# Rewrite of the dense feed-forward phase: 512-column tiles, normalisation of the next tile interleaved with the current one, and a streamed residual

A Trainium2 kernel in raw Bass for eight cores, reviewed for correctness before it was run.

## The reference

~~~python
import math
import jax, jax.numpy as jnp
from jax import lax
import numpy as np
D_MODEL = 1024
BATCH = 8
SEQ = 4096
DEPTH = 4
CHUNK = 64
N_MIXERS = 2
SSM_GROUP = 16
SSM_GROUPS = D_MODEL // SSM_GROUP
SSM_STATE = 64
DT_MIN = 1e-3
DT_MAX = 1e-1
POOL_WINDOWS = (2, 4, 8, 16)
POOL_GROUP = D_MODEL // len(POOL_WINDOWS)
D_FF = ((8 * D_MODEL // 3 + 127) // 128) * 128
N_EXPERTS = 8
TOP_K = 2
D_FF_EXPERT = 7 * D_MODEL // 2
N_EVEN = (DEPTH + 1) // 2
N_ODD = DEPTH // 2
EPS = 1e-6
kernel_name = 'hybrid_s5_pool_moe_adaln'
def _rmsnorm(x, g):
    xf = x.astype(jnp.float32)
    y = xf * lax.rsqrt(jnp.mean(xf * xf, axis=-1, keepdims=True) + EPS)
    return (y * g.astype(jnp.float32)).astype(x.dtype)
def _modulate(h, shift, scale):
    return h * (1 + scale[:, None, :]) + shift[:, None, :]
def _scan_combine(e1, e2):
    a1r, a1i, b1r, b1i = e1
    a2r, a2i, b2r, b2i = e2
    return (a2r * a1r - a2i * a1i,
            a2r * a1i + a2i * a1r,
            a2r * b1r - a2i * b1i + b2r,
            a2r * b1i + a2i * b1r + b2i)
def _s5_mixer(h, w_in, log_dt, lam_re, lam_im, b_re, b_im, c_re, c_im, d_skip, w_glu, w_out):
    f32 = jnp.float32
    bsz, seq, _ = h.shape
    n_chunks = seq // CHUNK
    u = (h @ w_in).astype(f32).reshape(bsz, n_chunks, CHUNK, SSM_GROUPS, SSM_GROUP)
    dt = jnp.exp(log_dt.astype(f32))[:, None]
    lr = lam_re.astype(f32)
    li = lam_im.astype(f32)
    mag = jnp.exp(lr * dt)
    a_re = mag * jnp.cos(li * dt)
    a_im = mag * jnp.sin(li * dt)
    den = lr * lr + li * li
    nr = a_re - 1
    coef_re = (nr * lr + a_im * li) / den
    coef_im = (a_im * lr - nr * li) / den
    br = b_re.astype(f32)
    bi = b_im.astype(f32)
    bbar_re = coef_re[..., None] * br - coef_im[..., None] * bi
    bbar_im = coef_re[..., None] * bi + coef_im[..., None] * br
    steps = jnp.arange(1, CHUNK + 1, dtype=f32)[:, None, None]
    pmag = jnp.exp(lr * dt * steps)
    pow_re = pmag * jnp.cos(li * dt * steps)
    pow_im = pmag * jnp.sin(li * dt * steps)
    cr = c_re.astype(f32)
    ci = c_im.astype(f32)
    dd = d_skip.astype(f32)
    def chunk_step(carry, u_c):
        s_re, s_im = carry
        bu_re = jnp.einsum('bkgh,gph->bkgp', u_c, bbar_re)
        bu_im = jnp.einsum('bkgh,gph->bkgp', u_c, bbar_im)
        ar = jnp.broadcast_to(a_re, bu_re.shape)
        ai = jnp.broadcast_to(a_im, bu_re.shape)
        _, _, x_re, x_im = lax.associative_scan(_scan_combine, (ar, ai, bu_re, bu_im), axis=1)
        x_re = x_re + pow_re * s_re[:, None] - pow_im * s_im[:, None]
        x_im = x_im + pow_re * s_im[:, None] + pow_im * s_re[:, None]
        y_c = (jnp.einsum('bkgp,ghp->bkgh', x_re, cr)
               - jnp.einsum('bkgp,ghp->bkgh', x_im, ci)
               + dd * u_c)
        return (x_re[:, -1], x_im[:, -1]), y_c
    init = (jnp.zeros((bsz, SSM_GROUPS, SSM_STATE), f32),
            jnp.zeros((bsz, SSM_GROUPS, SSM_STATE), f32))
    _, ys = lax.scan(chunk_step, init, jnp.moveaxis(u, 1, 0))
    y = jnp.moveaxis(ys, 0, 1).reshape(bsz, seq, D_MODEL)
    z = jax.nn.gelu(y)
    z = z * jax.nn.sigmoid(z @ w_glu.astype(f32))
    return z.astype(h.dtype) @ w_out
def _pool_mixer(h, w_in, w_mix, scale, w_out):
    f32 = jnp.float32
    bsz, seq, _ = h.shape
    u = (h @ w_in).astype(f32)
    cs = jnp.cumsum(u, axis=1)
    t = jnp.arange(1, seq + 1, dtype=f32)[:, None]
    outs = []
    for g, w in enumerate(POOL_WINDOWS):
        sl = slice(g * POOL_GROUP, (g + 1) * POOL_GROUP)
        csg = cs[..., sl]
        lagged = jnp.pad(csg, ((0, 0), (w, 0), (0, 0)))[:, :seq]
        mean = (csg - lagged) / jnp.minimum(t, w)
        outs.append((mean - u[..., sl]) @ w_mix[g].astype(f32))
    z = jnp.concatenate(outs, axis=-1) * scale.astype(f32)
    return z.astype(h.dtype) @ w_out
def _swiglu(h, w1, w3, w2):
    return (jax.nn.silu(h @ w1) * (h @ w3)) @ w2
def _moe(h, router_w, router_b, w1, w3, w2):
    f32 = jnp.float32
    bsz, seq, d = h.shape
    tok = h.reshape(bsz * seq, d)
    logits = (tok @ router_w).astype(f32) + router_b.astype(f32)
    top_v, top_i = lax.top_k(logits, TOP_K)
    gates = jax.nn.softmax(top_v, axis=-1)
    weight = jnp.sum(jax.nn.one_hot(top_i, N_EXPERTS, dtype=f32) * gates[..., None], axis=1)
    out = jnp.zeros((bsz * seq, d), f32)
    for e in range(N_EXPERTS):
        out = out + weight[:, e:e + 1] * _swiglu(tok, w1[e], w3[e], w2[e]).astype(f32)
    return out.astype(h.dtype).reshape(bsz, seq, d)
def setup_inputs(seed: int = 0) -> dict:
    key = jax.random.key(seed)
    ks = jax.random.split(key, 29)
    f32 = jnp.float32
    D = D_MODEL
    G, P, H = SSM_GROUPS, SSM_STATE, SSM_GROUP
    def nrm(k, shape, s):
        return jax.random.normal(k, shape, f32) * s
    n_idx = jnp.arange(P, dtype=f32)
    return {
        'x': nrm(ks[0], (BATCH, SEQ, D), 1.0),
        'c': nrm(ks[1], (BATCH, D), 1.0),
        'ada_w': nrm(ks[2], (DEPTH, D, 6 * D), 0.5 * D ** -0.5),
        'ada_b': nrm(ks[3], (DEPTH, 6 * D), 0.02),
        'norm_g': 1.0 + nrm(ks[4], (DEPTH, 2, D), 0.02),
        'ssm_in': nrm(ks[5], (N_EVEN, D, D), D ** -0.5),
        'ssm_log_dt': jax.random.uniform(ks[6], (N_EVEN, G), f32, math.log(DT_MIN), math.log(DT_MAX)),
        'ssm_lam_re': -0.5 + nrm(ks[7], (N_EVEN, G, P), 0.01),
        'ssm_lam_im': math.pi * n_idx + nrm(ks[8], (N_EVEN, G, P), 0.01),
        'ssm_b_re': nrm(ks[9], (N_EVEN, G, P, H), (2 * H) ** -0.5),
        'ssm_b_im': nrm(ks[10], (N_EVEN, G, P, H), (2 * H) ** -0.5),
        'ssm_c_re': nrm(ks[11], (N_EVEN, G, H, P), (2 * P) ** -0.5),
        'ssm_c_im': nrm(ks[12], (N_EVEN, G, H, P), (2 * P) ** -0.5),
        'ssm_d': nrm(ks[13], (N_EVEN, G, H), 1.0),
        'ssm_glu': nrm(ks[14], (N_EVEN, D, D), D ** -0.5),
        'ssm_out': nrm(ks[15], (N_EVEN, D, D), D ** -0.5),
        'pool_in': nrm(ks[16], (N_ODD, D, D), D ** -0.5),
        'pool_mix': nrm(ks[17], (N_ODD, len(POOL_WINDOWS), POOL_GROUP, POOL_GROUP), POOL_GROUP ** -0.5),
        'pool_scale': 1.0 + nrm(ks[18], (N_ODD, D), 0.1),
        'pool_out': nrm(ks[19], (N_ODD, D, D), D ** -0.5),
        'ffn_w1': nrm(ks[20], (N_EVEN, D, D_FF), D ** -0.5),
        'ffn_w3': nrm(ks[21], (N_EVEN, D, D_FF), D ** -0.5),
        'ffn_w2': nrm(ks[22], (N_EVEN, D_FF, D), D_FF ** -0.5),
        'router_w': nrm(ks[23], (N_ODD, D, N_EXPERTS), D ** -0.5),
        'router_b': nrm(ks[24], (N_ODD, N_EXPERTS), 0.01),
        'moe_w1': nrm(ks[25], (N_ODD, N_EXPERTS, D, D_FF_EXPERT), D ** -0.5),
        'moe_w3': nrm(ks[26], (N_ODD, N_EXPERTS, D, D_FF_EXPERT), D ** -0.5),
        'moe_w2': nrm(ks[27], (N_ODD, N_EXPERTS, D_FF_EXPERT, D), D_FF_EXPERT ** -0.5),
        'final_g': 1.0 + nrm(ks[28], (D,), 0.02),
    }
def reference(x, c, ada_w, ada_b, norm_g, ssm_in, ssm_log_dt, ssm_lam_re, ssm_lam_im,
              ssm_b_re, ssm_b_im, ssm_c_re, ssm_c_im, ssm_d, ssm_glu, ssm_out,
              pool_in, pool_mix, pool_scale, pool_out, ffn_w1, ffn_w3, ffn_w2,
              router_w, router_b, moe_w1, moe_w3, moe_w2, final_g):
    cond = jax.nn.silu(c)
    for i in range(DEPTH):
        j = i // 2
        mod = cond @ ada_w[i] + ada_b[i]
        sh1, sc1, g1, sh2, sc2, g2 = jnp.split(mod, 6, axis=-1)
        h = _modulate(_rmsnorm(x, norm_g[i, 0]), sh1, sc1)
        if i % N_MIXERS == 0:
            y = _s5_mixer(h, ssm_in[j], ssm_log_dt[j], ssm_lam_re[j], ssm_lam_im[j],
                          ssm_b_re[j], ssm_b_im[j], ssm_c_re[j], ssm_c_im[j], ssm_d[j],
                          ssm_glu[j], ssm_out[j])
        else:
            y = _pool_mixer(h, pool_in[j], pool_mix[j], pool_scale[j], pool_out[j])
        x = x + g1[:, None, :] * y
        h = _modulate(_rmsnorm(x, norm_g[i, 1]), sh2, sc2)
        if i % 2 == 0:
            y = _swiglu(h, ffn_w1[j], ffn_w3[j], ffn_w2[j])
        else:
            y = _moe(h, router_w[j], router_b[j], moe_w1[j], moe_w3[j], moe_w2[j])
        x = x + g2[:, None, :] * y
    return _rmsnorm(x, final_g)
~~~

## The kernel before

This version passed the check below.

Parts that the change does not touch are left out, as marked.

~~~python
import itertools
import math
import numpy as np
from contextlib import ExitStack
import concourse.bass as bass
import concourse.mybir as mybir
from concourse.bass_utils import run_bass_kernel_spmd
F32 = mybir.dt.float32
BF16 = mybir.dt.bfloat16
I32 = mybir.dt.int32
ALU = mybir.AluOpType
AF = mybir.ActivationFunctionType
D = 1024
SEQ = 4096
NB = 8
KC = 8
DEPTH = 4
DFF = 2816
NFC = DFF // 128
NE = 8
DFE = 3584
NBLK = (SEQ * 2 + NE * 511) // 512
EPS = 1e-6
MAG = 12582912.0
TWO_PI = 2.0 * math.pi
ENGS = ("pe", "dve", "act", "pool", "sp")
SAME_ENGINE_SYNC = True
DMA_RING = 8
SEM_CHUNK = 24000
class _Op:
    __slots__ = ("eng", "fn", "deps", "dma", "idx", "qidx", "waits")
class Prog:
# ... lines 33 to 39 left out
    def op(self, eng, fn, reads=(), writes=(), dma=False):
# ... lines 41 to 72 left out
        return oid
    def barrier(self):
        lasts = {}
        dma_recent = {}
# ... lines 77 to 96 left out
    def emit(self, stack):
# ... lines 98 to 104 left out
        for i, o in enumerate(ops):
            E = o.eng
# ... lines 107 to 110 left out
            for j in sorted(o.deps):
# ... lines 112 to 121 left out
                else:
                    F = d.eng
# ... lines 124 to 156 left out
        for e in ENGS:
            k = (nsig[e] + SEM_CHUNK - 1) // SEM_CHUNK
            eng_sems[e] = [stack.enter_context(nc.semaphore(f"s_{e}_{c}")) for c in range(k)]
        ring = {}
        for e in ENGS:
            if self.dma_count[e] > 0:
                ring[e] = [stack.enter_context(nc.semaphore(f"r_{e}_{c}")) for c in range(DMA_RING)]
# ... lines 164 to 175 left out
        def emit_engine(e, h):
            for i, o in enumerate(ops):
# ... lines 178 to 191 left out
                if o.dma:
                    ins.then_inc(ring[e][o.qidx % DMA_RING], 16)
                elif i in sig:
                    sn = sig[i]
                    ins.then_inc(eng_sems[e][sn // SEM_CHUNK], 1)
            if self.dma_count[e] > 0:
                for pj in dma_ids[e][-DMA_RING:]:
# ... lines 199 to 230 left out
class Ctx:
    pass
def mm_acc(e, out, pairs):
    n = len(pairs)
    ins = None
    for i, (l, r) in enumerate(pairs):
        ins = e.matmul(out, lhsT=l, rhs=r, start=(i == 0), stop=(i == n - 1))
    return ins
def norm_mod(P, C, xt, xkey, h, hkey, gs, sh, bufs, tag, ncols, ps, pskey, h32=None, tmptag=None):
    sqb, tmp, rs = bufs
    if tmptag is None:
# ... lines 242 to 248 left out
    for k in range(KC):
# ... lines 250 to 258 left out
        else:
            P.op("act", lambda e, k=k: e.activation(out=h[:, k, :], in_=tmp[:, k, :], func=AF.Identity,
                                                    bias=sh[:, k:k + 1], scale=1.0),
                 reads=[(tmptag, "tmp", k)], writes=[(hkey, k)])
def frac_round(P, eng, out, in_, tmp, rkeys, wkeys, tkey):
    P.op(eng, lambda e: e.tensor_scalar(out=tmp, in0=in_, scalar1=MAG, scalar2=None, op0=ALU.add),
         reads=rkeys, writes=[tkey])
# ... lines 266 to 269 left out
def xview(ap):
    return ap.rearrange("(kc p) t -> p kc t", p=128)
def adaln_group(P, C, layer, gq, awb, key, psm):
    src = C.d_adaw[layer].rearrange("(kc p) n -> p kc n", p=128)[:, :, gq * 512:(gq + 1) * 512]
    P.op("pool", lambda e: e.dma_start(out=awb, in_=src), writes=[key], dma=True)
# ... lines 275 to 282 left out
    P.op("pe", f, reads=[key, "cndb"], writes=[("psm", layer)])
def adaln_finish(P, C, layer, psm):
    i = layer
    P.op("dve", lambda e: e.tensor_tensor(out=C.mod[:, i * 48:(i + 1) * 48], in0=psm[:, 0:48], in1=C.adab[:, i * 48:(i + 1) * 48], op=ALU.add),
# ... lines 287 to 309 left out
def load_w_sq(P, C, dst, src, key):
    v = src.rearrange("(kc p) n -> p kc n", p=128)
    N = v.shape[2]
# ... lines 313 to 318 left out
def phase_s5(P, C, A, li, src, dst, sid, did):
    nc = C.nc
    j = li // 2
    T = 512
    NT = SEQ // T
# ... lines 324 to 330 left out
    nCiT = A.bf16(32, 128)
    kw_in = load_w_sq(P, C, w_in, C.d_ssm_in[j], "w_in")
    kw_glu = load_w_sq(P, C, w_glu, C.d_ssm_glu[j], "w_glu")
    kw_out = load_w_sq(P, C, w_out, C.d_ssm_out[j], "w_out")
    RHO = A.f32(32)
    THF = A.f32(32)
    BASE = A.f32(32, 8)
    ST_R = A.f32(32)
    ST_I = A.f32(32)
# ... lines 340 to 345 left out
    P.op("dve", lambda e: e.memset(ST_I, 0.0), writes=["ST_I"])
    P.op("act", lambda e: e.activation(out=t32[0], in_=pq[:, 2, :], func=AF.Exp), reads=["pq"], writes=["t32_0"])
    P.op("dve", lambda e: e.tensor_tensor(out=t32[1], in0=pq[:, 0, :], in1=t32[0], op=ALU.mult),
         reads=["pq", "t32_0"], writes=["t32_1"])
    P.op("act", lambda e: e.activation(out=RHO, in_=t32[1], func=AF.Exp), reads=["t32_1"], writes=["RHO"])
    P.op("dve", lambda e: e.tensor_tensor(out=t32[1], in0=pq[:, 1, :], in1=t32[0], op=ALU.mult),
         reads=["pq", "t32_0", "RHO"], writes=["t32_1"])
# ... lines 353 to 357 left out
    frac_round(P, "dve", t32[1], t32[0], t32[2], ["t32_0"], ["t32_1"], "t32_2")
    for tt in range(NT):
        P.op("dve", lambda e, tt=tt: e.tensor_scalar(out=t32[0], in0=t32[1], scalar1=float(tt), scalar2=None, op0=ALU.mult),
             reads=["t32_1"], writes=["t32_0"])
        frac_round(P, "dve", BASE[:, :, tt], t32[0], t32[2], ["t32_0"], [("BASE", tt)], "t32_2")
    CH = 1024
# ... lines 364 to 368 left out
    NQC = CH // 128
    for cc in range(4096 // CH):
# ... lines 371 to 379 left out
        lr, lim, ldt = rowp
        P.op("act", lambda e: e.activation(out=w[0], in_=ldt, func=AF.Exp), reads=["rowp2"], writes=["w0"])
        P.op("dve", lambda e: e.tensor_tensor(out=w[1], in0=lr, in1=w[0], op=ALU.mult), reads=["rowp0", "w0"], writes=["w1"])
        P.op("act", lambda e: e.activation(out=w[2], in_=w[1], func=AF.Exp), reads=["w1"], writes=["w2"])
        P.op("dve", lambda e: e.tensor_tensor(out=w[3], in0=lim, in1=w[0], op=ALU.mult), reads=["rowp1", "w0"], writes=["w3"])
        P.op("dve", lambda e: e.tensor_scalar(out=w[3], in0=w[3], scalar1=1.0 / TWO_PI, scalar2=None, op0=ALU.mult),
             reads=["w3"], writes=["w3"])
        frac_round(P, "dve", w[4], w[3], w[5], ["w3"], ["w4"], "w5")
        P.op("act", lambda e: e.activation(out=w[5], in_=w[4], func=AF.Sin, scale=TWO_PI), reads=["w4"], writes=["w5"])
        P.op("act", lambda e: e.activation(out=w[6], in_=w[4], func=AF.Abs), reads=["w4"], writes=["w6"])
        P.op("act", lambda e: e.activation(out=w[6], in_=w[6], func=AF.Sin, scale=-TWO_PI, bias=C.halfpi_col),
             reads=["w6"], writes=["w6"])
        P.op("dve", lambda e: e.tensor_tensor(out=w[6], in0=w[6], in1=w[2], op=ALU.mult), reads=["w6", "w2"], writes=["w6"])
        P.op("dve", lambda e: e.tensor_tensor(out=w[5], in0=w[5], in1=w[2], op=ALU.mult), reads=["w5", "w2"], writes=["w5"])
        P.op("dve", lambda e: e.tensor_scalar(out=w[6], in0=w[6], scalar1=-1.0, scalar2=None, op0=ALU.add), reads=["w6"], writes=["w6"])
        P.op("dve", lambda e: e.tensor_tensor(out=w[7], in0=lr, in1=lr, op=ALU.mult), reads=["rowp0"], writes=["w7"])
        P.op("dve", lambda e: e.tensor_tensor(out=w[8], in0=lim, in1=lim, op=ALU.mult), reads=["rowp1"], writes=["w8"])
        P.op("dve", lambda e: e.tensor_tensor(out=w[7], in0=w[7], in1=w[8], op=ALU.add), reads=["w7", "w8"], writes=["w7"])
        P.op("dve", lambda e: e.reciprocal(out=w[7], in_=w[7]), reads=["w7"], writes=["w7"])
        P.op("dve", lambda e: e.tensor_tensor(out=w[8], in0=w[6], in1=lr, op=ALU.mult), reads=["w6", "rowp0"], writes=["w8"])
        P.op("dve", lambda e: e.tensor_tensor(out=w[9], in0=w[5], in1=lim, op=ALU.mult), reads=["w5", "rowp1"], writes=["w9"])
# ... lines 401 to 410 left out
        civ = nCiT[:, q0:q0 + NQC, :].rearrange("p a b -> p (a b)")
        P.op("dve", lambda e: e.tensor_tensor(out=w[1], in0=w[8], in1=bt[0], op=ALU.mult), reads=["w8", "bt0"], writes=["w1"])
        P.op("dve", lambda e: e.tensor_tensor(out=w[2], in0=w[9], in1=bt[1], op=ALU.mult), reads=["w9", "bt1"], writes=["w2"])
        P.op("dve", lambda e, brv=brv: e.tensor_tensor(out=brv, in0=w[1], in1=w[2], op=ALU.subtract),
             reads=["w1", "w2"], writes=[("BrT", cc)])
        P.op("dve", lambda e: e.tensor_tensor(out=w[1], in0=w[8], in1=bt[1], op=ALU.mult), reads=["w8", "bt1", ("BrT", cc)], writes=["w1"])
        P.op("dve", lambda e: e.tensor_tensor(out=w[2], in0=w[9], in1=bt[0], op=ALU.mult), reads=["w9", "bt0", ("BrT", cc)], writes=["w2"])
        P.op("dve", lambda e, biv=biv: e.tensor_tensor(out=biv, in0=w[1], in1=w[2], op=ALU.add),
             reads=["w1", "w2"], writes=[("BiT", cc)])
        P.op("act", lambda e, crv=crv: e.copy(out=crv, in_=ct[0]), reads=["ct0"], writes=[("CrT", cc)])
        P.op("act", lambda e, civ=civ: e.mul(out=civ, in_=ct[1], mul=-1.0), reads=["ct1"], writes=[("nCiT", cc)])
    P.barrier()
    A.o = mark
    xt = A.f32(KC, T)
    tmp = A.f32(KC, T)
    sqb = A.bf16(KC, T)
    rs = A.f32(T)
    h = A.bf16(KC, T)
    u = A.bf16(KC, T)
    zb = A.bf16(KC, T)
    z2b = A.bf16(KC, T)
    y32 = tmp
    NPB = 2
    G = [A.f32(T) for _ in range(NPB)]
    FS = [A.f32(T) for _ in range(NPB)]
    COS = [A.f32(T) for _ in range(NPB)]
    SIN = [A.f32(T) for _ in range(NPB)]
    wr = [A.f32(T) for _ in range(NPB)]
    wi = [A.f32(T) for _ in range(NPB)]
    xr = [A.bf16(T) for _ in range(NPB)]
    xi = [A.bf16(T) for _ in range(NPB)]
    RAB = A.f32(T)
# ... lines 443 to 447 left out
    p2 = A.f32(T)
    sg = A.f32(T)
    PS = C.PS
    gs = C.gs[:, li, 0, :]
    sh = C.mod[:, li * 48 + 0: li * 48 + 8]
    g1 = C.mod[:, li * 48 + 16: li * 48 + 24]
    sv = xview(src)
    dv = xview(dst)
    NQ = 32
    def stage_a(t, q):
        b = q % NPB
        P.op("act", lambda e: e.activation(out=G[b], in_=C.tloc, func=AF.Identity, scale=THF[:, q:q + 1], bias=BASE[:, q, t:t + 1]),
             reads=[], writes=[("G", b)])
        P.op("act", lambda e: e.activation(out=RAB, in_=G[b], func=AF.Identity, bias=C.magp_col, scale=1.0),
             reads=[("G", b)], writes=[("RAB",)])
        P.op("act", lambda e: e.activation(out=RAB, in_=RAB, func=AF.Identity, bias=C.magn_col, scale=1.0),
             reads=[("RAB",)], writes=[("RAB",)])
        P.op("dve", lambda e: e.tensor_tensor(out=FS[b], in0=G[b], in1=RAB, op=ALU.subtract),
             reads=[("G", b), ("RAB",)], writes=[("FS", b)])
        P.op("act", lambda e: e.activation(out=SIN[b], in_=FS[b], func=AF.Sin, scale=TWO_PI), reads=[("FS", b)], writes=[("SIN", b)])
        P.op("act", lambda e: e.activation(out=COS[b], in_=FS[b], func=AF.Abs), reads=[("FS", b)], writes=[("COS", b)])
        P.op("act", lambda e: e.activation(out=COS[b], in_=COS[b], func=AF.Sin, scale=-TWO_PI, bias=C.halfpi_col),
             reads=[("COS", b)], writes=[("COS", b)])
    def stage_bproj(q):
# ... lines 472 to 474 left out
        pi_ = pr + 1
        P.op("pe", lambda e: e.matmul(PS[pr], lhsT=BrT[:, q, :], rhs=u[:, dc, :], start=True, stop=True),
             reads=[("u", dc)], writes=[("ps", pr)])
        P.op("pe", lambda e: e.matmul(PS[pi_], lhsT=BiT[:, q, :], rhs=u[:, dc, :], start=True, stop=True),
             reads=[("u", dc)], writes=[("ps", pi_)])
    def stage_scan(q):
# ... lines 481 to 494 left out
    def stage_rot(q):
        b = q % NPB
        P.op("pool", lambda e: e.tensor_copy(out=ST_R[:, q:q + 1], in_=wr[b][:, T - 1:T]), reads=[("wr", b)], writes=[("ST_R", q)])
        P.op("pool", lambda e: e.tensor_copy(out=ST_I[:, q:q + 1], in_=wi[b][:, T - 1:T]), reads=[("wi", b)], writes=[("ST_I", q)])
        P.op("pool", lambda e: e.tensor_tensor(out=p1, in0=wr[b], in1=COS[b], op=ALU.mult), reads=[("wr", b), ("COS", b)], writes=[("p1",)])
        P.op("pool", lambda e: e.tensor_tensor(out=p2, in0=wi[b], in1=SIN[b], op=ALU.mult), reads=[("wi", b), ("SIN", b)], writes=[("p2",)])
        P.op("pool", lambda e: e.tensor_tensor(out=xr[b], in0=p1, in1=p2, op=ALU.subtract), reads=[("p1",), ("p2",)], writes=[("xr", b)])
        P.op("pool", lambda e: e.tensor_tensor(out=p1, in0=wr[b], in1=SIN[b], op=ALU.mult), reads=[("wr", b), ("SIN", b), ("xr", b)], writes=[("p1",)])
        P.op("pool", lambda e: e.tensor_tensor(out=p2, in0=wi[b], in1=COS[b], op=ALU.mult), reads=[("wi", b), ("COS", b), ("xr", b)], writes=[("p2",)])
        P.op("pool", lambda e: e.tensor_tensor(out=xi[b], in0=p1, in1=p2, op=ALU.add), reads=[("p1",), ("p2",)], writes=[("xi", b)])
    def stage_cproj(q):
        b = q % NPB
        dc = q // 4
        qq = q % 4
        P.op("pe", lambda e: e.matmul(PS[3], lhsT=CrT[:, q, :], rhs=xr[b], start=(qq == 0), stop=False),
             reads=[("xr", b)], writes=[("ps", 3)])
        P.op("pe", lambda e: e.matmul(PS[3], lhsT=nCiT[:, q, :], rhs=xi[b], start=False, stop=(qq == 3)),
             reads=[("xi", b)], writes=[("ps", 3)])
        if qq == 3:
            P.op("dve", lambda e: e.scalar_tensor_tensor(out=y32[:, dc, :], in0=u[:, dc, :], scalar=Dt[:, dc:dc + 1], in1=PS[3],
                                                         op0=ALU.mult, op1=ALU.add),
                 reads=[("ps", 3), ("u", dc)], writes=[("y32", dc)])
            P.op("act", lambda e: e.activation(out=zb[:, dc, :], in_=y32[:, dc, :], func=AF.Gelu_apprx_tanh),
                 reads=[("y32", dc)], writes=[("zb", dc)])
    def head(t):
        P.op("sp", lambda e: e.dma_start(out=xt, in_=sv[:, :, t * T:(t + 1) * T]), reads=[(sid, t)], writes=["xt"], dma=True)
        stage_a(t, 0)
        norm_mod(P, C, xt, "xt", h, "h", gs, sh, (sqb, tmp, rs), "nm", T, PS[0], "ps0")
        for m in range(KC):
            pb = 1 + (m % 2)
            P.op("pe", lambda e, m=m, pb=pb: mm_acc(e, PS[pb], [(w_in[:, k, m * 128:(m + 1) * 128], h[:, k, :]) for k in range(KC)]),
                 reads=[("h", k) for k in range(KC)], writes=[("ps", pb)])
            P.op("act", lambda e, m=m, pb=pb: e.copy(out=u[:, m, :], in_=PS[pb]), reads=[("ps", pb)], writes=[("u", m)])
    def glu_piece(m):
        pb = 1 + (m % 2)
        P.op("pe", lambda e: mm_acc(e, PS[pb], [(w_glu[:, k, m * 128:(m + 1) * 128], zb[:, k, :]) for k in range(KC)]),
             reads=[("zb", k) for k in range(KC)], writes=[("ps", pb)])
        P.op("act", lambda e: e.activation(out=sg, in_=PS[pb], func=AF.Sigmoid), reads=[("ps", pb)], writes=["sg"])
        P.op("dve", lambda e: e.tensor_tensor(out=z2b[:, m, :], in0=zb[:, m, :], in1=sg, op=ALU.mult),
             reads=["sg", ("zb", m)], writes=[("z2b", m)])
    def out_piece(m):
        pb = 1 + (m % 2)
        P.op("pe", lambda e: mm_acc(e, PS[pb], [(w_out[:, k, m * 128:(m + 1) * 128], z2b[:, k, :]) for k in range(KC)]),
             reads=[("z2b", k) for k in range(KC)], writes=[("ps", pb)])
        P.op("dve", lambda e: e.scalar_tensor_tensor(out=xt[:, m, :], in0=PS[pb], scalar=g1[:, m:m + 1], in1=xt[:, m, :],
                                                     op0=ALU.mult, op1=ALU.add),
             reads=[("ps", pb), "xt"], writes=["xt"])
    def tail_piece(t, i, reload):
        if i == 0 and reload:
            P.op("sp", lambda e: e.dma_start(out=xt, in_=sv[:, :, t * T:(t + 1) * T]), reads=[(sid, t)], writes=["xt"], dma=True)
        if i < 3:
            for m in range(3 * i, min(KC, 3 * i + 3)):
                glu_piece(m)
        elif i < 11:
            out_piece(i - 3)
            if i == 10:
                P.op("sp", lambda e: e.dma_start(out=dv[:, :, t * T:(t + 1) * T], in_=xt), reads=["xt"], writes=[(did, t)], dma=True)
    def core(t, extra=None):
        stage_bproj(0)
        for q in range(NQ):
            if q + 1 < NQ:
                stage_a(t, q + 1)
                stage_bproj(q + 1)
            stage_scan(q)
            stage_rot(q)
            if q >= 1:
                stage_cproj(q - 1)
            if extra is not None and q < 11:
                extra(q)
        stage_cproj(NQ - 1)
    head(0)
    core(0)
    for t in range(1, NT):
        head(t)
        core(t, extra=lambda i, tt=t - 1: tail_piece(tt, i, True))
    for i in range(11):
        tail_piece(NT - 1, i, True)
    P.barrier()
def phase_ffn(P, C, A, li, src, dst, sid, did):
    j = li // 2
    T = 256
    NT = SEQ // T
    A.reset()
    w1 = A.bf16(KC, DFF)
    w3 = A.bf16(KC, DFF)
    w2 = A.bf16(NFC, D)
    load_w_sq(P, C, w1, C.d_ffn_w1[j], "w1")
    load_w_sq(P, C, w3, C.d_ffn_w3[j], "w3")
    v2 = C.d_ffn_w2[j].rearrange("(fc p) n -> p fc n", p=128)
    for f0 in range(0, NFC, 4):
        f1 = min(NFC, f0 + 4)
        P.op("pool", lambda e, f0=f0, f1=f1: e.dma_start(out=w2[:, f0:f1, :], in_=v2[:, f0:f1, :]), writes=[("w2", f0)], dma=True)
    P.barrier()
    xt = [A.f32(KC, T) for _ in range(2)]
    sqb = [A.bf16(KC, T) for _ in range(2)]
    rs = [A.f32(T) for _ in range(2)]
    h = [A.bf16(KC, T) for _ in range(2)]
    tmp = A.f32(KC, T)
    a = A.bf16(NFC, T)
    sg = [A.f32(T) for _ in range(2)]
    awb = A.bf16(KC, 512)
    PS = C.PS
    gs = C.gs[:, li, 1, :]
    sh = C.mod[:, li * 48 + 24: li * 48 + 32]
    g2 = C.mod[:, li * 48 + 40: li * 48 + 48]
    sv = xview(src)
    dv = xview(dst)
    nxt = li + 1
    for t in range(NT):
        bb = t % 2
        xk = ("xt", bb)
        hk = ("h", bb)
        P.op("sp", lambda e, t=t, bb=bb: e.dma_start(out=xt[bb], in_=sv[:, :, t * T:(t + 1) * T]), reads=[(sid, t)], writes=[xk], dma=True)
        norm_mod(P, C, xt[bb], xk, h[bb], hk, gs, sh, (sqb[bb], tmp, rs[bb]), ("nm", bb), T, PS[0], "ps0", tmptag="nmT")
        if nxt < DEPTH and t < 12:
            adaln_group(P, C, nxt, t, awb, "awb", PS[7])
            if t == 11:
                adaln_finish(P, C, nxt, PS[7])
        for fc in range(NFC):
            pg = 1 + 2 * (fc % 2)
            pu = pg + 1
            b = fc % 2
            P.op("pe", lambda e, fc=fc, pg=pg, bb=bb: mm_acc(e, PS[pg][:, 0:T], [(w1[:, k, fc * 128:(fc + 1) * 128], h[bb][:, k, :]) for k in range(KC)]),
                 reads=[(hk, k) for k in range(KC)], writes=[("ps", pg)])
            P.op("pe", lambda e, fc=fc, pu=pu, bb=bb: mm_acc(e, PS[pu][:, 0:T], [(w3[:, k, fc * 128:(fc + 1) * 128], h[bb][:, k, :]) for k in range(KC)]),
                 reads=[(hk, k) for k in range(KC)], writes=[("ps", pu)])
            P.op("act", lambda e, pg=pg, b=b: e.activation(out=sg[b], in_=PS[pg][:, 0:T], func=AF.Silu), reads=[("ps", pg)], writes=[("sg", b)])
            P.op("dve", lambda e, fc=fc, pu=pu, b=b: e.tensor_tensor(out=a[:, fc, :], in0=PS[pu][:, 0:T], in1=sg[b], op=ALU.mult),
                 reads=[("ps", pu), ("sg", b)], writes=[("a", fc)])
        for m in range(KC):
            pb = 5 + (m % 2)
            P.op("pe", lambda e, m=m, pb=pb: mm_acc(e, PS[pb][:, 0:T], [(w2[:, fc, m * 128:(m + 1) * 128], a[:, fc, :]) for fc in range(NFC)]),
                 reads=[("a", fc) for fc in range(NFC)], writes=[("ps", pb)])
            P.op("dve", lambda e, m=m, pb=pb, bb=bb: e.scalar_tensor_tensor(out=xt[bb][:, m, :], in0=PS[pb][:, 0:T], scalar=g2[:, m:m + 1], in1=xt[bb][:, m, :],
                                                                          op0=ALU.mult, op1=ALU.add),
                 reads=[("ps", pb), xk], writes=[xk])
        P.op("sp", lambda e, t=t, bb=bb: e.dma_start(out=dv[:, :, t * T:(t + 1) * T], in_=xt[bb]), reads=[xk], writes=[(did, t)], dma=True)
    P.barrier()
def phase_pool(P, C, A, li, src, dst, sid, did):
    j = li // 2
    T = 512
    NT = SEQ // T
    HALO = 16
    A.reset()
    w_in = A.bf16(KC, D)
    w_out = A.bf16(KC, D)
    wmix = A.bf16(4, 2, 256)
    psc = A.f32(KC)
    load_w_sq(P, C, w_in, C.d_pool_in[j], "w_in")
    load_w_sq(P, C, w_out, C.d_pool_out[j], "w_out")
    for wg in range(4):
        P.op("pool", lambda e, wg=wg: e.dma_start(out=wmix[:, wg, :, :], in_=C.d_pool_mix[j][wg].rearrange("(kc p) n -> p kc n", p=128)),
             writes=[("wmix", wg)], dma=True)
    P.op("sp", lambda e: e.dma_start(out=psc, in_=C.d_pool_scale[j]), writes=["psc"], dma=True)
    P.barrier()
    xt = [A.f32(KC, T) for _ in range(2)]
    sqb = [A.bf16(KC, T) for _ in range(2)]
    rs = [A.f32(T) for _ in range(2)]
    h = [A.bf16(KC, T) for _ in range(2)]
    dm = [A.bf16(KC, T) for _ in range(2)]
    tmp = A.f32(KC, T)
    U = A.f32(KC, HALO + T)
    SA = A.f32(HALO + T)
    SB = A.f32(HALO + T)
    zb = A.bf16(KC, T)
    inv0 = A.f32(4, T)
    awb = A.bf16(KC, 512)
    P.op("sp", lambda e: e.dma_start(out=inv0, in_=C.d_inv0), writes=["inv0"], dma=True)
    P.op("dve", lambda e: e.memset(U, 0.0), writes=[("U", k) for k in range(KC)])
    PS = C.PS
    gs = C.gs[:, li, 0, :]
    sh = C.mod[:, li * 48 + 0: li * 48 + 8]
    g1 = C.mod[:, li * 48 + 16: li * 48 + 24]
    sv = xview(src)
    dv = xview(dst)
    W = (2, 4, 8, 16)
    nxt = li + 1
    for t in range(NT):
        bb = t % 2
        xk = ("xt", bb)
        hk = ("h", bb)
        P.op("sp", lambda e, t=t, bb=bb: e.dma_start(out=xt[bb], in_=sv[:, :, t * T:(t + 1) * T]), reads=[(sid, t)], writes=[xk], dma=True)
        norm_mod(P, C, xt[bb], xk, h[bb], hk, gs, sh, (sqb[bb], tmp, rs[bb]), ("nm", bb), T, PS[0], "ps0", tmptag="nmT")
        if nxt < DEPTH and t < 6:
            for gq in (2 * t, 2 * t + 1):
                adaln_group(P, C, nxt, gq, awb, "awb", PS[7])
            if t == 5:
                adaln_finish(P, C, nxt, PS[7])
        for m in range(KC):
            pb = 1 + (m % 2)
            wgi = m // 2
            wsz = W[wgi]
            P.op("pe", lambda e, m=m, pb=pb, bb=bb: mm_acc(e, PS[pb], [(w_in[:, k, m * 128:(m + 1) * 128], h[bb][:, k, :]) for k in range(KC)]),
                 reads=[(hk, k) for k in range(KC)], writes=[("ps", pb)])
            if t > 0:
                P.op("act", lambda e, m=m: e.copy(out=U[:, m, 0:HALO], in_=U[:, m, T:T + HALO]), reads=[("U", m)], writes=[("U", m)])
# ... lines 691 to 696 left out
            while sh_ < wsz:
# ... lines 698 to 705 left out
                sh_ *= 2
            dmk = ("dm", bb, m)
            if t == 0:
                P.op("dve", lambda e, cur=cur, wgi=wgi: e.tensor_tensor(out=cur[:, HALO:HALO + T], in0=cur[:, HALO:HALO + T],
                                                                          in1=inv0[:, wgi, :], op=ALU.mult),
                     reads=[curk, "inv0"], writes=[curk])
                P.op("dve", lambda e, cur=cur, m=m, bb=bb: e.tensor_tensor(out=dm[bb][:, m, :], in0=cur[:, HALO:HALO + T],
                                                                             in1=U[:, m, HALO:HALO + T], op=ALU.subtract),
                     reads=[curk, ("U", m)], writes=[dmk])
            else:
                P.op("dve", lambda e, cur=cur, m=m, wsz=wsz, bb=bb: e.scalar_tensor_tensor(out=dm[bb][:, m, :], in0=cur[:, HALO:HALO + T],
                                                                                             scalar=1.0 / wsz, in1=U[:, m, HALO:HALO + T],
                                                                                             op0=ALU.mult, op1=ALU.subtract),
                     reads=[curk, ("U", m)], writes=[dmk])
        for wgi in range(4):
            for mo in range(2):
                m = 2 * wgi + mo
                pb = 3 + (m % 2)
                P.op("pe", lambda e, wgi=wgi, mo=mo, pb=pb, bb=bb: mm_acc(e, PS[pb], [(wmix[:, wgi, ki, mo * 128:(mo + 1) * 128], dm[bb][:, 2 * wgi + ki, :])
                                                                                    for ki in range(2)]),
                     reads=[("dm", bb, 2 * wgi), ("dm", bb, 2 * wgi + 1)], writes=[("ps", pb)])
                P.op("act", lambda e, m=m, pb=pb: e.activation(out=zb[:, m, :], in_=PS[pb], func=AF.Identity, scale=psc[:, m:m + 1]),
                     reads=[("ps", pb)], writes=[("zb", m)])
        for m in range(KC):
            pb = 5 + (m % 2)
            P.op("pe", lambda e, m=m, pb=pb: mm_acc(e, PS[pb], [(w_out[:, k, m * 128:(m + 1) * 128], zb[:, k, :]) for k in range(KC)]),
                 reads=[("zb", k) for k in range(KC)], writes=[("ps", pb)])
            P.op("dve", lambda e, m=m, pb=pb, bb=bb: e.scalar_tensor_tensor(out=xt[bb][:, m, :], in0=PS[pb], scalar=g1[:, m:m + 1], in1=xt[bb][:, m, :],
                                                                          op0=ALU.mult, op1=ALU.add),
                 reads=[("ps", pb), xk], writes=[xk])
        P.op("sp", lambda e, t=t, bb=bb: e.dma_start(out=dv[:, :, t * T:(t + 1) * T], in_=xt[bb]), reads=[xk], writes=[(did, t)], dma=True)
    P.barrier()
def routing_tables(P, C, A, j, L, NB_BLK, BS):
    ge = A.f32(NE, 32)
    R = A.f32(NE, 32)
    cmp_ = A.f32(NE, 32)
    selb = A.bf16(NE, 32)
    f1 = A.f32(NE, 32)
    f2 = A.f32(NE, 32)
    tot = A.f32(NE, 32)
# ... lines 746 to 748 left out
    red = A.f32(32)
    v1 = A.f32(32)
    dd = A.f32(32)
    nb = A.f32(NE)
# ... lines 753 to 762 left out
    P.op("sp", lambda e: e.dma_start(out=fl(seg), in_=C.d_seg), writes=["seg"], dma=True)
    P.op("pool", lambda e: e.dma_start(out=utri, in_=C.d_utri), writes=["utri"], dma=True)
    P.op("sp", lambda e: e.dma_start(out=ib, in_=C.d_iotab[:, 0:NB_BLK]), writes=["ib"], dma=True)
    P.op("sp", lambda e: e.dma_start(out=fl(cc9), in_=C.d_cc9[j]), writes=["cc9"], dma=True)
# ... lines 767 to 770 left out
    for k in range(NE):
# ... lines 772 to 776 left out
        if k < NE - 1:
            P.op("dve", lambda e, k=k: e.tensor_tensor(out=cmp_[:, k + 1:NE, :], in0=L[:, k:k + 1, :].to_broadcast([128, NE - 1 - k, 32]),
                                                       in1=L[:, k + 1:NE, :], op=ALU.is_ge), reads=Lk, writes=["ge1"])
            P.op("dve", lambda e, k=k: e.tensor_tensor(out=R[:, k + 1:NE, :], in0=R[:, k + 1:NE, :], in1=cmp_[:, k + 1:NE, :], op=ALU.add),
                 reads=["ge1", "R"], writes=["R"])
    P.op("dve", lambda e: e.tensor_scalar(out=fl(f1), in0=fl(R), scalar1=0.5, scalar2=None, op0=ALU.is_lt), reads=["R"], writes=["f1"])
    P.op("dve", lambda e: e.tensor_scalar(out=fl(ge), in0=fl(R), scalar1=1.5, scalar2=None, op0=ALU.is_lt),
         reads=["R"], writes=["ge0", "sel"])
    P.op("dve", lambda e: e.tensor_tensor(out=fl(f2), in0=fl(ge), in1=fl(f1), op=ALU.subtract), reads=["sel", "f1"], writes=["f2"])
    P.op("dve", lambda e: e.tensor_copy(out=fl(selb), in_=fl(ge)), reads=["sel"], writes=["selb"])
    pm = lambda a: a.rearrange("p e i -> p i e")
    AX = mybir.AxisListType.X
    P.op("dve", lambda e: e.tensor_tensor(out=fl(R), in0=fl(L), in1=fl(f1), op=ALU.mult), reads=["f1"] + Lk, writes=["R"])
    P.op("dve", lambda e: e.reduce_sum(out=v1, in_=pm(R), axis=AX), reads=["R"], writes=["v1"])
    P.op("dve", lambda e: e.tensor_tensor(out=fl(cmp_), in0=fl(L), in1=fl(f2), op=ALU.mult), reads=["f2"] + Lk, writes=["ge1"])
    P.op("dve", lambda e: e.reduce_sum(out=red, in_=pm(cmp_), axis=AX), reads=["ge1"], writes=["red"])
    P.op("dve", lambda e: e.tensor_tensor(out=dd, in0=v1, in1=red, op=ALU.subtract), reads=["v1", "red"], writes=["dd"])
    P.op("act", lambda e: e.activation(out=C.g1w, in_=dd, func=AF.Sigmoid), reads=["dd"], writes=["g1w"])
    P.op("act", lambda e: e.activation(out=C.g2w, in_=dd, func=AF.Sigmoid, scale=-1.0), reads=["dd"], writes=["g2w"])
    P.op("pe", lambda e: e.matmul(C.PS[2][:, 0:256], lhsT=utri, rhs=fl(selb), start=True, stop=True), reads=["utri", "selb"], writes=[("ps", 2)])
    P.op("pe", lambda e: e.matmul(C.PS[3][:, 0:256], lhsT=C.ones_bf, rhs=fl(selb), start=True, stop=True), reads=["selb"], writes=[("ps", 3)])
    P.op("dve", lambda e: e.tensor_copy(out=fl(tot), in_=C.PS[3][:, 0:256]), reads=[("ps", 3)], writes=["tot"])
    P.op("dve", lambda e: e.tensor_tensor_scan(out=fl(cs), data0=fl(seg), data1=fl(tot), initial=0.0, op0=ALU.mult, op1=ALU.add),
# ... lines 800 to 810 left out
    P.op("dve", lambda e: e.tensor_tensor(out=cs, in0=cs, in1=off.unsqueeze(2).to_broadcast([128, NE, 32]), op=ALU.add),
         reads=["cs", "off"], writes=["cs"])
    for fsel, fk, dst, dk in ((f1, "f1", C.sl1, "sl1"), (f2, "f2", C.sl2, "sl2")):
        P.op("dve", lambda e, fsel=fsel: e.tensor_tensor(out=fl(R), in0=fl(cs), in1=fl(fsel), op=ALU.mult), reads=["cs", fk], writes=["R"])
        P.op("dve", lambda e: e.reduce_sum(out=red, in_=pm(R), axis=AX), reads=["R"], writes=["red"])
# ... lines 816 to 824 left out
def dyn_load(C, e, dst, view, idx, top):
    r = e.alloc_register(f"wofs{C.uid()}")
    e.reg_load(r, C.offi[0:1, idx:idx + 1])
    v = e.snap(r, donate=True, min_val=0, max_val=top)
    ins = e.dma_start(out=dst, in_=bass.AP(view.tensor, v + view.offset if view.offset else v, view.ap))
    e.free_register(r)
    for x in ins.ins.ins:
        if isinstance(x, mybir.RegisterAccessPattern):
            e.free_register(bass.RegisterHandle(x.regref, e.engine))
    return ins
def phase_moe(P, C, A, li, src, dst, sid, did, final_out=None):
    j = li // 2
    T = 512
    NT = SEQ // T
    PS = C.PS
    gs = C.gs[:, li, 1, :]
    sh = C.mod[:, li * 48 + 24: li * 48 + 32]
    g2 = C.mod[:, li * 48 + 40: li * 48 + 48]
    sv = xview(src)
    dv = xview(dst)
    Xs, Ys = C.Xs, C.Ys
    A.reset()
# ... lines 847 to 852 left out
    L = A.f32(NE, 32)
# ... lines 854 to 856 left out
    mark1 = A.o
    xt = A.f32(KC, T)
    tmp = A.f32(KC, T)
    h32 = A.f32(KC, T)
    hv = A.bf16(KC, T)
    sqb = A.bf16(KC, T)
    rs = A.f32(T)
    P.op("sp", lambda e: e.dma_start(out=rw, in_=C.d_router_w[j]), writes=["rw"], dma=True)
    P.op("sp", lambda e: e.dma_start(out=rbb, in_=C.d_router_b[j]), writes=["rbb"], dma=True)
    for t in range(NT):
        P.op("sp", lambda e, t=t: e.dma_start(out=xt, in_=sv[:, :, t * T:(t + 1) * T]), reads=[(sid, t)], writes=["xt"], dma=True)
        norm_mod(P, C, xt, "xt", hv, "hv", gs, sh, (sqb, tmp, rs), "nm", T, PS[0], "ps0", h32=h32)
        for sub in range(4):
            i = t * 4 + sub
            P.op("pe", lambda e, sub=sub: mm_acc(e, PS[1][:, 0:NE], [(h32[:, k, sub * 128:(sub + 1) * 128], rw[:, k, :]) for k in range(KC)]),
                 reads=[("nm", "h32", k) for k in range(KC)] + ["rw"], writes=[("ps", 1)])
            P.op("dve", lambda e, i=i: e.tensor_tensor(out=L[:, :, i], in0=PS[1][:, 0:NE], in1=rbb, op=ALU.add), reads=[("ps", 1), "rbb"], writes=[("L", i)])
            pb = 4 + sub
            pst = PS[pb].bitcast(BF16)
            def tr(e, sub=sub, pst=pst):
                ins = None
                for k in range(KC):
                    ins = e.transpose(pst[:, k * 128:(k + 1) * 128], hv[:, k, sub * 128:(sub + 1) * 128], C.ident_bf)
                return ins
            P.op("pe", tr, reads=[("hv", k) for k in range(KC)], writes=[("ps", pb)])
            P.op("dve", lambda e, i=i, pst=pst: e.tensor_copy(out=hT[:, i, :], in_=pst), reads=[("ps", pb)], writes=[("hT", i)])
    routing_tables(P, C, A, j, L, NBLK, T)
    for i in range(32):
        for c, sl in ((0, C.sl1), (1, C.sl2)):
            P.op("pool", lambda e, i=i, sl=sl: e.indirect_dma_start(
                out=Xs, out_offset=bass.IndirectOffsetOnAxis(ap=sl[:, i:i + 1], axis=0), in_=hT[:, i, :], in_offset=None),
                reads=[("hT", i), "sl%d" % (c + 1)], writes=[("Xs", c, i)], dma=True)
    P.barrier()
    A.o = mark0
    NW = 3
    FG = 512
    NFG = DFE // FG
    NFT = DFE // 128
    A.align()
    XT = [A.bf16(KC, T) for _ in range(2)]
# ... lines 897 to 958 left out
    NYB = 4
# ... lines 960 to 1005 left out
def phase_final(P, C, A, src, dst, sid, did, do_norm=True):
    T = 512
    NT = SEQ // T
# ... lines 1009 to 1012 left out
    PS = C.PS
# ... lines 1014 to 1030 left out
def build_program(n_phases=8):
    nc = bass.Bass("TRN2", target_bir_lowering=False)
    C = Ctx()
    C.nc = nc
    def din(name, shape):
        return nc.dram_tensor(name, list(shape), F32, kind="ExternalInput").ap()
# ... lines 1037 to 1070 left out
    C.Xs = nc.dram_tensor("Xs", [NBLK * 512, D], BF16, kind="Internal").ap()
    C.Ys = nc.dram_tensor("Ys", [NBLK * 512, D], F32, kind="Internal").ap()
    d_out = nc.dram_tensor("outT", [D, SEQ], F32, kind="ExternalOutput").ap()
    xa = nc.dram_tensor("xa", [D, SEQ], F32, kind="Internal").ap()
    xb = nc.dram_tensor("xb", [D, SEQ], F32, kind="Internal").ap()
    with ExitStack() as st:
        P = Prog(nc)
        sb = lambda name, shape, dt=F32: st.enter_context(nc.sbuf_tensor(name, list(shape), dt))
        arena = sb("arena", (128, 50 * 1024 + 512))[:]
        A = Arena(arena)
# ... lines 1081 to 1096 left out
        C.PS = [st.enter_context(nc.psum_tensor(f"ps{i}", [128, 512], F32))[:] for i in range(8)]
# ... lines 1098 to 1234 left out
_CACHE = {}
# ... lines 1236 to 1244 left out
~~~

## The change

The phase now works on 512-column tiles, so each matmul fills a PSUM bank and fewer instructions are issued. The barrier after the weight loads is gone: weights arrive in column pieces with their own keys, and each matmul waits only for its piece. The norm of tile t+1 and the next layer's adaLN projection are spread through the gate/up loop of tile t. Because the norm overwrites `xt`, the residual is read again in 128-row slices through a ring of four `xr` buffers, updated and stored slice by slice.

~~~diff
--- before.py
+++ after.py
@@ -571,65 +571,122 @@
         tail_piece(NT - 1, i, True)
     P.barrier()
 def phase_ffn(P, C, A, li, src, dst, sid, did):
     j = li // 2
-    T = 256
+    T = 512
     NT = SEQ // T
     A.reset()
     w1 = A.bf16(KC, DFF)
     w3 = A.bf16(KC, DFF)
     w2 = A.bf16(NFC, D)
-    load_w_sq(P, C, w1, C.d_ffn_w1[j], "w1")
-    load_w_sq(P, C, w3, C.d_ffn_w3[j], "w3")
+    xt = A.f32(KC, T)
+    h = A.bf16(KC, T)
+    a = A.bf16(NFC, T)
+    xr = [A.f32(T) for _ in range(4)]
+    sg = [A.f32(T) for _ in range(2)]
+    sq = [A.bf16(T) for _ in range(2)]
+    rs = A.f32(T)
+    awb = A.bf16(KC, 256)
+    v1 = C.d_ffn_w1[j].rearrange("(kc p) n -> p kc n", p=128)
+    v3 = C.d_ffn_w3[j].rearrange("(kc p) n -> p kc n", p=128)
     v2 = C.d_ffn_w2[j].rearrange("(fc p) n -> p fc n", p=128)
-    for f0 in range(0, NFC, 4):
-        f1 = min(NFC, f0 + 4)
-        P.op("pool", lambda e, f0=f0, f1=f1: e.dma_start(out=w2[:, f0:f1, :], in_=v2[:, f0:f1, :]), writes=[("w2", f0)], dma=True)
-    P.barrier()
-    xt = [A.f32(KC, T) for _ in range(2)]
-    sqb = [A.bf16(KC, T) for _ in range(2)]
-    rs = [A.f32(T) for _ in range(2)]
-    h = [A.bf16(KC, T) for _ in range(2)]
-    tmp = A.f32(KC, T)
-    a = A.bf16(NFC, T)
-    sg = [A.f32(T) for _ in range(2)]
-    awb = A.bf16(KC, 512)
+    for c in range(0, DFF, 512):
+        c1 = min(DFF, c + 512)
+        P.op("pool", lambda e, c=c, c1=c1: e.dma_start(out=w1[:, :, c:c1], in_=v1[:, :, c:c1]), writes=[("w1", c // 512)], dma=True)
+        P.op("pool", lambda e, c=c, c1=c1: e.dma_start(out=w3[:, :, c:c1], in_=v3[:, :, c:c1]), writes=[("w3", c // 512)], dma=True)
+    for c in range(2):
+        P.op("pool", lambda e, c=c: e.dma_start(out=w2[:, :, c * 512:(c + 1) * 512], in_=v2[:, :, c * 512:(c + 1) * 512]), writes=[("w2", c)], dma=True)
     PS = C.PS
     gs = C.gs[:, li, 1, :]
     sh = C.mod[:, li * 48 + 24: li * 48 + 32]
     g2 = C.mod[:, li * 48 + 40: li * 48 + 48]
     sv = xview(src)
     dv = xview(dst)
     nxt = li + 1
+    vada = C.d_adaw[nxt].rearrange("(kc p) n -> p kc n", p=128)
+    def load_xt(t):
+        P.op("sp", lambda e: e.dma_start(out=xt, in_=sv[:, :, t * T:(t + 1) * T]), reads=[(sid, t)], writes=[("xt", k) for k in range(KC)], dma=True)
+    def norm_sq(k):
+        P.op("act", lambda e: e.activation(out=sq[k % 2], in_=xt[:, k, :], func=AF.Square), reads=[("xt", k)], writes=[("sq", k % 2)])
+        P.op("pe", lambda e: e.matmul(PS[0], lhsT=C.ones_bf, rhs=sq[k % 2], start=(k == 0), stop=(k == KC - 1)),
+             reads=[("sq", k % 2)], writes=[("ps", 0)])
+    def norm_rs():
+        P.op("act", lambda e: e.activation(out=rs, in_=PS[0], func=AF.Sqrt, bias=C.eps_col, scale=1.0 / D), reads=[("ps", 0)], writes=["rs"])
+        P.op("dve", lambda e: e.reciprocal(out=rs, in_=rs), reads=["rs"], writes=["rs"])
+    def norm_x(k):
+        P.op("dve", lambda e: e.scalar_tensor_tensor(out=xt[:, k, :], in0=xt[:, k, :], scalar=gs[:, k:k + 1], in1=rs, op0=ALU.mult, op1=ALU.mult),
+             reads=[("xt", k), "rs"], writes=[("xt", k)])
+    def norm_h(k):
+        P.op("act", lambda e: e.activation(out=h[:, k, :], in_=xt[:, k, :], func=AF.Identity, bias=sh[:, k:k + 1], scale=1.0),
+             reads=[("xt", k)], writes=[("h", k)])
+    def ada_load(g):
+        P.op("pool", lambda e: e.dma_start(out=awb, in_=vada[:, :, g * 256:(g + 1) * 256]), writes=["awb"], dma=True)
+    def ada_mm(g):
+        def f(e):
+            ins = None
+            for jj in range(2):
+                col = g * 2 + jj
+                for k in range(KC):
+                    ins = e.matmul(PS[7][:, col:col + 1], lhsT=awb[:, k, jj * 128:(jj + 1) * 128], rhs=C.cndb[:, k:k + 1],
+                                   start=(k == 0), stop=(k == KC - 1))
+            return ins
+        P.op("pe", f, reads=["awb"], writes=[("psm", nxt)])
+    def load_xr(t, m):
+        P.op("sp", lambda e: e.dma_start(out=xr[m % 4], in_=sv[:, m, t * T:(t + 1) * T]), reads=[(sid, t)], writes=[("xr", m % 4)], dma=True)
+    load_xt(0)
+    for k in range(KC):
+        norm_sq(k)
+    norm_rs()
+    for k in range(KC):
+        norm_x(k)
+        norm_h(k)
     for t in range(NT):
-        bb = t % 2
-        xk = ("xt", bb)
-        hk = ("h", bb)
-        P.op("sp", lambda e, t=t, bb=bb: e.dma_start(out=xt[bb], in_=sv[:, :, t * T:(t + 1) * T]), reads=[(sid, t)], writes=[xk], dma=True)
-        norm_mod(P, C, xt[bb], xk, h[bb], hk, gs, sh, (sqb[bb], tmp, rs[bb]), ("nm", bb), T, PS[0], "ps0", tmptag="nmT")
-        if nxt < DEPTH and t < 12:
-            adaln_group(P, C, nxt, t, awb, "awb", PS[7])
-            if t == 11:
-                adaln_finish(P, C, nxt, PS[7])
+        more = t + 1 < NT
         for fc in range(NFC):
             pg = 1 + 2 * (fc % 2)
             pu = pg + 1
             b = fc % 2
-            P.op("pe", lambda e, fc=fc, pg=pg, bb=bb: mm_acc(e, PS[pg][:, 0:T], [(w1[:, k, fc * 128:(fc + 1) * 128], h[bb][:, k, :]) for k in range(KC)]),
-                 reads=[(hk, k) for k in range(KC)], writes=[("ps", pg)])
-            P.op("pe", lambda e, fc=fc, pu=pu, bb=bb: mm_acc(e, PS[pu][:, 0:T], [(w3[:, k, fc * 128:(fc + 1) * 128], h[bb][:, k, :]) for k in range(KC)]),
-                 reads=[(hk, k) for k in range(KC)], writes=[("ps", pu)])
-            P.op("act", lambda e, pg=pg, b=b: e.activation(out=sg[b], in_=PS[pg][:, 0:T], func=AF.Silu), reads=[("ps", pg)], writes=[("sg", b)])
-            P.op("dve", lambda e, fc=fc, pu=pu, b=b: e.tensor_tensor(out=a[:, fc, :], in0=PS[pu][:, 0:T], in1=sg[b], op=ALU.mult),
+            P.op("pe", lambda e, fc=fc, pg=pg: mm_acc(e, PS[pg], [(w1[:, k, fc * 128:(fc + 1) * 128], h[:, k, :]) for k in range(KC)]),
+                 reads=[("h", k) for k in range(KC)] + [("w1", fc // 4)], writes=[("ps", pg)])
+            P.op("pe", lambda e, fc=fc, pu=pu: mm_acc(e, PS[pu], [(w3[:, k, fc * 128:(fc + 1) * 128], h[:, k, :]) for k in range(KC)]),
+                 reads=[("h", k) for k in range(KC)] + [("w3", fc // 4)], writes=[("ps", pu)])
+            P.op("act", lambda e, pg=pg, b=b: e.activation(out=sg[b], in_=PS[pg], func=AF.Silu), reads=[("ps", pg)], writes=[("sg", b)])
+            P.op("dve", lambda e, fc=fc, pu=pu, b=b: e.tensor_tensor(out=a[:, fc, :], in0=PS[pu], in1=sg[b], op=ALU.mult),
                  reads=[("ps", pu), ("sg", b)], writes=[("a", fc)])
+            if nxt < DEPTH and 1 <= t <= 6:
+                g0 = (t - 1) * 4
+                if fc in (1, 6, 11, 16):
+                    ada_load(g0 + (1, 6, 11, 16).index(fc))
+                if fc in (5, 10, 15, 20):
+                    ada_mm(g0 + (5, 10, 15, 20).index(fc))
+            if fc == 2:
+                for m in range(4):
+                    load_xr(t, m)
+            if more:
+                if fc == 3:
+                    load_xt(t + 1)
+                if 8 <= fc < 16:
+                    norm_sq(fc - 8)
+                if fc == 17:
+                    norm_rs()
+                if fc in (18, 19, 20, 21):
+                    norm_x(2 * (fc - 18))
+                    norm_x(2 * (fc - 18) + 1)
+        if nxt < DEPTH and t == 6:
+            adaln_finish(P, C, nxt, PS[7])
+        if more:
+            for k in range(KC):
+                norm_h(k)
         for m in range(KC):
             pb = 5 + (m % 2)
-            P.op("pe", lambda e, m=m, pb=pb: mm_acc(e, PS[pb][:, 0:T], [(w2[:, fc, m * 128:(m + 1) * 128], a[:, fc, :]) for fc in range(NFC)]),
-                 reads=[("a", fc) for fc in range(NFC)], writes=[("ps", pb)])
-            P.op("dve", lambda e, m=m, pb=pb, bb=bb: e.scalar_tensor_tensor(out=xt[bb][:, m, :], in0=PS[pb][:, 0:T], scalar=g2[:, m:m + 1], in1=xt[bb][:, m, :],
-                                                                          op0=ALU.mult, op1=ALU.add),
-                 reads=[("ps", pb), xk], writes=[xk])
-        P.op("sp", lambda e, t=t, bb=bb: e.dma_start(out=dv[:, :, t * T:(t + 1) * T], in_=xt[bb]), reads=[xk], writes=[(did, t)], dma=True)
+            P.op("pe", lambda e, m=m, pb=pb: mm_acc(e, PS[pb], [(w2[:, fc, m * 128:(m + 1) * 128], a[:, fc, :]) for fc in range(NFC)]),
+                 reads=[("a", fc) for fc in range(NFC)] + [("w2", m // 4)], writes=[("ps", pb)])
+            P.op("dve", lambda e, m=m, pb=pb: e.scalar_tensor_tensor(out=xr[m % 4], in0=PS[pb], scalar=g2[:, m:m + 1], in1=xr[m % 4],
+                                                                     op0=ALU.mult, op1=ALU.add),
+                 reads=[("ps", pb), ("xr", m % 4)], writes=[("xr", m % 4)])
+            P.op("sp", lambda e, t=t, m=m: e.dma_start(out=dv[:, m, t * T:(t + 1) * T], in_=xr[m % 4]), reads=[("xr", m % 4)], writes=[(did, t, m)], dma=True)
+            if m + 4 < KC:
+                load_xr(t, m + 4)
     P.barrier()
 def phase_pool(P, C, A, li, src, dst, sid, did):
     j = li // 2
     T = 512
~~~

## The check

The check is the build for the chip, then a run in the instruction-level simulator with its race detector on. The run must end, and the outputs must be finite and agree with the reference within bounds. The ways it can end:

A. it passes
B. a data race: two accesses to the same memory (SBUF, PSUM or DRAM) that nothing orders, a PSUM bank conflict among them
C. a semaphore race: a wait that different increments can meet, or an increment or clear that is not ordered with a wait and can change what the wait sees
D. deadlock or hang: instructions wait on each other for ever, whether the build finds the cycle, the simulator stops, or the run times out
E. NaN or inf turns up in an output or on the way
F. wrong values: finite, but they differ from the reference by more than the check allows
G. a read of memory that was never written or still holds another tile's data, or an access out of bounds
H. the build refuses the kernel: no space, an operand or instruction that the hardware rules do not allow, or a check of the builder such as low-precision accumulation
I. the chip stops the program with an error

## The review, before the run

**Space.** In bytes per partition: three weights at 45056 make 135168. `xt` adds 16384, `h` 8192, `a` 22528, four `xr` 8192, two `sg` 4096, two `sq` 2048, `rs` 2048 and `awb` 4096. The sum is 202752. The arena holds 51712 fp32 words, which is 206848 bytes, so it fits. Every tile is allocated before first use and none overlap.

**Weights without the barrier.** Pieces are written under `("w1", c // 512)`, c = 0..2560, so indices 0..5. Column block fc lies in piece `fc // 4`, also 0..5, and the last piece ends at 2816. `w2` is split by output column, and `("w2", m // 4)` matches `c * 512`. Fourteen pool DMAs exceed the eight-semaphore ring. Individual waits are therefore sound only if a ring slot is not reused in flight; that code is left out, though the final wait on `dma_ids[e][-DMA_RING:]` fits such gating.

**`xt`.** `load_xt(t + 1)` at fc 3 writes all eight `("xt", k)` keys. It waits for the `norm_h` reads of tile t, emitted before this trip. `norm_sq` runs at fc 8..15 (k 0..7), `norm_rs` at 17, and `norm_x` at 18..21 in pairs (0,1)..(6,7). Each `norm_x` follows its square by key. Nothing needs the raw `xt` later, because the residual comes from `xr`.

**`h` and `a`.** `norm_h` for t+1 is emitted after all 22 gate/up pairs, so write-after-read on `("h", k)` covers every matmul reader. The down projection reads only `a`. The next tile's `a` writes wait on `("a", fc)` readers.

**`xr` ring.** Slices 0..3 load at fc 2 and wait for stores 4..7 of the previous tile. After store m, `load_xr(t, m + 4)` writes the same slot and waits for that store. Order on sp is s0, l4, s1, l5, s2, l6, s3, l7, s4..s7. At the phase end the last eight DMAs are s2, l6, s3, l7 and s4..s7; s0 and s1 were already waited for by l4 and l5.

**DRAM keys.** Stores now use `(did, t, m)`, which no later `(sid, t)` read matches, so the next phase relies on the closing `P.barrier()`. The passing version did too: its 256-column `(did, t)` keys named different columns from the pool phase's 512-column `(sid, t)`. Incoming keys from phase_s5 match at T = 512.

**PSUM.** Bank 0 holds the norm sum, 1..4 gate/up, 5 and 6 the output, 7 adaLN. The bank 0 group stays open while other banks start groups. The PSUM page of the Trainium skill confines a start to its own bank and quadrants, so this is safe; phase_s5 already interleaves this way on bank 3. `norm_rs` and the next `norm_sq(0)` share `("ps", 0)`. A 512-column fp32 output is exactly one bank.

**adaLN.** Tiles 1..6 with four groups each give 24 groups of 256 columns, so `col = g * 2 + jj` covers 0..47. Loads at fc 1, 6, 11, 16 and matmuls at 5, 10, 15, 20 alternate on the key `awb`. `adaln_finish` follows group 23 at t = 6. `nxt` is only 1 or 3, so `C.d_adaw[nxt]` is in range. Dropping the `cndb` read key is safe, since barriers separate its setup from this phase.

**Deadlock.** All keyed dependencies point back in program order, and each engine runs in that order. No cycle can form.

**Closures.** Helpers bind k, t, m and g as parameters; loop lambdas bind by default arguments.

**Numerics.** The squares go to bf16 and the sum to fp32, then sqrt(sum/1024 + eps), reciprocal, `gs`, `rs` and the shift in fp32. `ones_bf` is 1.0, because routing uses it to count, so `1.0 / D` is the right scale.

**Least trust.** The omitted ring and barrier code carries more weight now, with per-piece DMA waits and no weight barrier. `C.eps_col` is not visible in the excerpt either. The `w2` DMA has 128 × 22 = 2816 rows, about 176 per engine, which looks modest.

Chances: A 88, B 3, C 2, D 1, E 1, F 2, G 1, H 2, I 0.

Forecast: A

## The result

The version passed the check. It also gave the right result on a Trainium2 chip.

## Why

The build, the race detector and the value check all passed, so the orderings below held in that run. The small slips described are read from the code and were not run.

**`h` is rewritten only after its last reader.** Gate and up matmuls read `h[:, k, :]` for all 22 values of `fc`. The calls `for k in range(KC): norm_h(k)` come after that loop and before the down projection, which reads `a` and `w2` but not `h`. Moving `norm_h` into the `fc` loop beside `norm_x` would leave no race, because the keys would still order every access. The later `fc` steps would then read some slices of the next tile's `h`, giving finite wrong values.

**The raw residual does not come from `xt`.** `norm_x` overwrites `xt` in place at `fc` 18 to 21, before tile t's residual add. The add therefore uses `in1=xr[m % 4]`, reloaded from `sv[:, m, t * T:(t + 1) * T]`. Keeping the old `in1=xt` form would have added the normalised next tile, or, on the last tile, that tile's own normalised values.

**The `xr` ring.** A slot is loaded, updated, stored, then reloaded by `load_xr(t, m + 4)`. All four steps name `("xr", m % 4)`. The four loads at `fc == 2` write slots last stored as slices 4 to 7 of the previous tile, and the same key makes them wait. Emitting `load_xr(t, m + 4)` before the add of slice m would have replaced the residual of slice m.

**The norm chain.** `load_xt(t + 1)` is emitted at `fc == 3`, after the previous `norm_h` reads. Squares follow at 8 to 15, `norm_rs` at 17 and `norm_x` at 18 to 21. All eight `xt` keys are named by the load, so each square waits for it. The two `sq` buffers are protected by `("sq", k % 2)`.

**`awb` and bank 7.** Loads at `fc` 1, 6, 11, 16 alternate with matmuls at 5, 10, 15, 20, so each group multiplies its own weights. Six tiles of four groups give 24 groups and 48 columns, and `adaln_finish` follows the last. Every column begins with `start=(k == 0)` in the same bank. The Trainium skill's page "PSUM — Partial Sum Buffer" says such a start clears written-bits over the whole bank and leaves the data. Because `k` is the inner loop, a column is complete before the next start. With `jj` inside `k`, the second column's start would have cleared the first column's bits, and the first column's next partial sum would have overwritten its sum so far.

**Bank 0.** The norm group stays open across several `fc` trips while gate and up groups start. Those use banks 1 to 4 and adaLN uses bank 7, so no other group's start reaches bank 0's bits. Another group's start in bank 0 while the norm group was open would have broken the sum.

**Weights.** The barrier after the loads is gone. Piece keys replace it: `fc // 4` and `c // 512` both run 0 to 5, and `m // 4` matches the two halves of `w2`. A reader naming the wrong piece could have read columns not yet loaded.

**DRAM.** Stores named `(did, t, m)` match no later `(sid, t)` read, so the next phase rests on the closing `P.barrier()`.

**Not settled.** How the omitted `Prog` code gates the eight-entry DMA ring, and what its barrier waits for, is not visible. The result shows that it sufficed here. No run with a part removed is shown, so the result does not say which waits were needed at run time.

## On a chip

The Trainium skill's page "PSUM — Partial Sum Buffer" says that two engines in one PSUM bank and quadrant at the same time raise an error on the chip instead of being arbitrated. The check counts a PSUM bank conflict as a data race and reported none. The reported chip run gave the right result, which speaks for that run only.

## The review in hindsight

The forecast was right. The deciding step was "`norm_h` for t+1 is emitted after all 22 gate/up pairs", together with the finding that nothing needs the raw `xt` because the residual comes from `xr`. Those are two of the places where correct key tracking alone would not have saved the values, and they were settled by where the calls stand and by which buffer the add reads.

The space sum, 202752 of 206848 bytes, was worked out with numbers and agrees with the build accepting the kernel. The order of the sp DMAs matches the printed code, while the ring code itself is not shown.

One real gap: on adaLN the review checked the group count and the `awb` alternation but not the repeated `start=(k == 0)` inside bank 7. The line that closes it is the nesting of `for k in range(KC)` inside `for jj in range(2)`, which finishes each column before the next start clears the bank's bits.

## What to carry to other kernels

When work for the next tile is spread through the current tile's loop, key tracking orders conflicting accesses that share a key as they were emitted, so check by position that each overwrite comes after the last reader of the old value. When a buffer becomes in-place, find where every later use of its raw contents now comes from. When a barrier is replaced by piece keys, compute both index ranges and confirm that reader and writer name the same piece. For PSUM, list which accumulation groups are open together and confirm that no start falls in another open group's bank.
